# A change to a kernel

A Trainium2 kernel in raw Bass. Each change is traced through the code before it is run; then its result is given, and at the end why.

## The inputs

From the reference program:

~~~python
D_MODEL = 1024
BATCH = 1
SEQ = 512
DEPTH = 1
MEM_TOKENS = 256
D_FF = 2816
NORM_EPS = 1e-6
GDN_HEADS = 4
GDN_HEAD_DIM = 128
GDN_WIDTH = GDN_HEADS * GDN_HEAD_DIM
GDN_CONV = 4
GDN_CHUNK = 64
MOBA_HEADS = 4
MOBA_HEAD_DIM = 64
MOBA_WIDTH = MOBA_HEADS * MOBA_HEAD_DIM
MOBA_BLOCK = 256
MOBA_TOPK = 3
MOBA_Q_BLOCK = 128
MEM_HEADS = 4
MEM_HEAD_DIM = 64
MEM_WIDTH = MEM_HEADS * MEM_HEAD_DIM
D_MIX = GDN_WIDTH + MOBA_WIDTH + MEM_WIDTH
IN_SPLITS = (GDN_WIDTH, GDN_WIDTH, GDN_WIDTH, GDN_WIDTH, GDN_HEADS, GDN_HEADS,
             MOBA_WIDTH, MOBA_WIDTH, MOBA_WIDTH, MEM_WIDTH)
kernel_name = "hymba_gdn_moba_macaron_layer"
_drawn_inputs = setup_inputs
def setup_inputs(seed: int = 0) -> dict:
    key = jax.random.key(seed)
    ks = jax.random.split(key, 24)
    f32 = jnp.float32
    L = DEPTH
    d_in = sum(IN_SPLITS)
    def dense(k, fan_in, fan_out):
        return jax.random.normal(k, (L, fan_in, fan_out), f32) * fan_in ** -0.5
    def gain(k, n):
        return 1.0 + 0.02 * jax.random.normal(k, (L, n), f32)
    dt = jnp.exp(jax.random.uniform(ks[8], (L, GDN_HEADS), f32, math.log(1e-3), math.log(1e-1)))
    return {
        "x": jax.random.normal(ks[0], (BATCH, SEQ, D_MODEL), f32),
        "mem": jax.random.normal(ks[1], (BATCH, MEM_TOKENS, D_MODEL), f32),
        "ffn1_norm": gain(ks[2], D_MODEL),
        "ffn1_w_gate": dense(ks[3], D_MODEL, D_FF),
        "ffn1_w_up": dense(ks[4], D_MODEL, D_FF),
        "ffn1_w_down": dense(ks[5], D_FF, D_MODEL),
        "mix_norm": gain(ks[6], D_MODEL),
        "w_in": dense(ks[7], D_MODEL, d_in),
        "gdn_conv_w": jax.random.normal(ks[9], (L, GDN_CONV, 3 * GDN_WIDTH), f32) * GDN_CONV ** -0.5,
        "gdn_a_log": jnp.log(jax.random.uniform(ks[10], (L, GDN_HEADS), f32, 1.0, 16.0)),
        "gdn_dt_bias": dt + jnp.log(-jnp.expm1(-dt)),
        "gdn_out_norm": gain(ks[11], GDN_HEAD_DIM),
        "moba_q_norm": gain(ks[12], MOBA_HEAD_DIM),
        "moba_k_norm": gain(ks[13], MOBA_HEAD_DIM),
        "mem_norm": gain(ks[14], D_MODEL),
        "w_mem_kv": dense(ks[15], D_MODEL, 2 * MEM_WIDTH),
        "mem_q_norm": gain(ks[16], MEM_HEAD_DIM),
        "mem_k_norm": gain(ks[17], MEM_HEAD_DIM),
        "w_out": dense(ks[18], D_MIX, D_MODEL),
        "ffn2_norm": gain(ks[19], D_MODEL),
        "ffn2_w_gate": dense(ks[20], D_MODEL, D_FF),
        "ffn2_w_up": dense(ks[21], D_MODEL, D_FF),
        "ffn2_w_down": dense(ks[22], D_FF, D_MODEL),
    }
def setup_inputs(seed=0):
    import zlib
    import numpy as np
    out = dict(_drawn_inputs(seed))
    spreads = {}
    factors = {'ffn1_norm': 5.773,
     'mix_norm': 4.022,
     'gdn_out_norm': 20.352,
     'moba_q_norm': 196.241,
     'moba_k_norm': 144.86,
     'mem_norm': 32.981,
     'mem_q_norm': 27.458,
     'mem_k_norm': 33.616,
     'ffn2_norm': 34.517}
    for name, (base, spread) in spreads.items():
        noise = np.random.default_rng([zlib.crc32(name.encode()), seed]).standard_normal(out[name].shape)
        drawn = base * np.exp(spread * noise) if base else spread * noise
        out[name] = __import__('jax').numpy.asarray(drawn.astype(out[name].dtype))
    for name, factor in factors.items():
        out[name] = (out[name] * factor).astype(out[name].dtype)
    return out
~~~

## The kernel

This version passes the check below. Parts that the changes do not touch are left out, as marked.

~~~python
from contextlib import ExitStack
import concourse.bass as bass
from concourse import mybir
F32 = mybir.dt.float32
F32R = mybir.dt.float32r
ALU = mybir.AluOpType
ACT = mybir.ActivationFunctionType
AX = mybir.AxisListType
P = 128
T = 512
NC_ = T // P
D = 1024
KD = D // P
M = 256
MC = M // P
FG = 2816 // 256
H = 4
DH = 64
EPS = 1e-6
SCALE = DH ** -0.5
LEVELS = 7
SLOPES = [2.0 ** (-8.0 * (h + 1) / H) for h in range(H)]
U_MEM = 2
PIECES = [0, 1, 2, 4, 6, 8]
NP = len(PIECES) - 1
ENDS = [PIECES.index(4) - 1, NP - 1]
PAIR = 512
U_IN = 10
MV = 256 + 8
U_OUT = U_IN + 12
U_FFN = [0, U_OUT + 4]
U_SECOND = [4, U_FFN[1] + 2]
RAW = 2
RING = 3
EARLY = 4
HALF = T // 2
K2 = KD // 2
PIECE = 512
SLOTS = RING * 4
CLASSIC = (3, 2)
FAST = tuple(FG - n for n in CLASSIC)
UNITS = U_SECOND[1] + 3 * (CLASSIC[1] - 1)
BODY = 18
POOLED = 14
USED = BODY * FAST[0] + 3
LAST_DOWN = tuple(BODY * n + 4 for n in FAST)
LATE = tuple((0, n - 1) for n in FAST)
F0 = FAST[0]
(T_B11, T_1, T_3, T_2, T_B21, T_B22, T_4) = range(7)
C_ID, C_UP, C_ONE, C_NEG, C_LEV = 0, P, 2 * P, 3 * P, 4 * P
C_IDC = C_LEV + (LEVELS - 1) * DH
C_REL = C_IDC + DH
C_SEL = C_REL + T
# ... lines 54 to 61 stand in the diff
S_DT = S_ALOG + H
S_N = S_DT + H
def build(nc, stream, fast_stream, x_in, mem_in, ab_in, small_in, const_in, out):
    with ExitStack() as ctx:
        arena_bytes = 208 * 1024
        arena = ctx.enter_context(nc.sbuf_tensor("arena", [P, (arena_bytes - 600) // 4], F32))
        base = (nc.sbuf_base - arena_bytes + 600 + 255) // 256 * 256
        cursor = [base]
        def place(name, shape, dt=F32, at=None):
            size = 4
            for n in shape[1:]:
                size *= n
            if at is None:
                at = cursor[0]
                cursor[0] += (size + 31) // 32 * 32
            return nc.alloc_sbuf_tensor_at(name, shape, dt, offset=at), at, at + (size + 31) // 32 * 32
        def operand(name, at):
            hi, _, low_at = place(f"{name}_hi", [P, K2, HALF], F32R, at=at)
            lo, _, _ = place(f"{name}_lo", [P, K2, HALF], F32R, at=low_at)
            total, _, _ = place(f"{name}_sum", [P, K2, HALF], at=low_at)
# ... lines 82 to 88 stand in the diff
        whi, whi_at, _ = place("whi", [P, RING, 2048], F32R)
        wlo, wlo_at, _ = place("wlo", [P, RING, 2048], F32R)
        rbc, _, _ = place("rbc", [P, T])
        cst, _, _ = place("cst", [P, C_N])
        small, _, _ = place("small", [P, S_N])
        rtm, _, _ = place("rtm", [P, 3, NC_])
        rmem, _, _ = place("rmem", [P, 2, MC])
        msq_, _, _ = place("stat_mean", [P, 48])
        root, _, _ = place("stat_root", [P, 48])
        newt, _, _ = place("stat_newton", [P, 48])
        inv0, _, _ = place("stat_inv", [P, 48])
        rqk, _, _ = place("rqk", [P, 8, NC_])
        ratt, _, _ = place("ratt", [P, 6, NC_, 2])
        rmk, _, _ = place("rmk", [P, MC, H])
        gain_qk, _, _ = place("gain_qk", [P, 2])
        gates, _, _ = place("gates", [P, 16, 16])
        picks, _, _ = place("picks", [P, 4], F32R)
        columns_, columns_at, _ = place("columns", [P, P])
        column_parts, _, _ = place("column_parts", [P, 2, 16], F32R, at=columns_at + 64 * 4)
        factor_parts, _, _ = place("factor_parts", [P, 2, 32], F32R, at=columns_at)
        rowmax, _, _ = place("rowmax", [P, 4])
        negmax, _, _ = place("negmax", [P, 4])
        rowsum, _, _ = place("rowsum", [P, 4])
        rowinv, _, _ = place("rowinv", [P, 4])
        cursor[0] = (cursor[0] + 255) // 256 * 256
        mid = cursor[0]
        qkv, _, _ = place("qkv", [P, 12, T])
        z, z_at, _ = place("z", [P, H, T])
        mq, _, _ = place("mq", [P, 2, T])
        mk, _, _ = place("mk", [P, 2, T])
        cq, cq_at, _ = place("cq", [P, 2, T])
        mv, _, _ = place("mv", [P, NC_, M])
        ck, _, _ = place("ck", [P, 2, M])
        cv, _, _ = place("cv", [P, MC, M])
        kt, kt_at, _ = place("kt", [P, NC_, H, P])
        pt, pt_at, _ = place("pt", [P, NC_, H, P])
        xt, xt_at, _ = place("xt", [P, NC_, H, P])
        dec, dec_at, _ = place("dec", [P, H, P])
        at_, at_at, _ = place("at", [P, 2, H, P])
        abr, _, _ = place("abr", [P, MV], at=dec_at)
        abhi, _, nxt = place("abhi", [P, MV], F32R, at=at_at)
        ablo, _, _ = place("ablo", [P, MV], F32R, at=nxt)
        _, spare, _ = place("spare", [P, T])
        top = cursor[0]
        assert top <= base + arena_bytes - 600, (top, base + arena_bytes)
        cin, _, nxt = place("cin", [P, 2, T + 4], at=kt_at)
        sqk, _, _ = place("sqk", [P, 4, T], at=xt_at)
        sqa, _, _ = place("sqa", [P, 4, T], at=z_at)
        blocks_, _, _ = place("blocks", [P, 2 * H, P], F32R, at=xt_at)
        blocks = blocks_[:, :, DH:P]
        pairs_pick, _, _ = place("pairs_pick", [P, 8, DH], F32R, at=z_at + 3 * T * 4)
# ... lines 140 to 147 left out
        mem_ptr, _, _ = place("mem_ptr", [P, 2, MC, P], at=xt_at + two)
# ... lines 149 to 151 left out
        rsb, _, nxt = place("rsb", [P, H, P], at=a_lo0)
        vsb, _, nxt = place("vsb", [P, H, P], at=nxt)
        state, _, _ = place("state", [P, 2, H, P], at=nxt)
        gbuf, _, nxt = place("gbuf", [P, 2, T], at=mid)
        raw_gate, _, _ = place("raw_gate", [P, 2048], at=nxt)
        hhi, _, nxt = place("hhi", [P, 4, T], F32R, at=nxt)
        hlo, _, nxt2 = place("hlo", [P, 4, T], F32R, at=nxt)
        sqx, _, _ = place("sqx", [P, KD, T], at=z_at)
        memx, _, nxt = place("memx", [P, KD, M], at=kt_at)
        memhi, _, nxt = place("memhi", [P, KD, M], F32R, at=nxt)
        memlo, _, nxt = place("memlo", [P, KD, M], F32R, at=nxt)
        memsq, _, _ = place("memsq", [P, KD, M], at=cq_at)
        warm, _, _ = place("warm", [P, P], F32R, at=mid)
        msum, _, _ = place("msum", [P, M], at=at_at + 3 * M * 4)
        p6_at = nxt2
        mksq, _, nxt2 = place("mksq", [P, 2, M], at=nxt2)
        ck_rows, _, _ = place("ck_rows", [P, MC, M], at=spare)
        assert nxt2 <= z_at
        ahi2, _, _ = place("ahi2", [P, KD, T], F32R, at=kt_at)
        alo2, _, _ = place("alo2", [P, KD, T], F32R, at=z_at)
        sqx2, _, nxt2 = place("sqx2", [P, KD, T], at=mid + 2 * T * 4)
        sum_hi, sum_lo, ones_r = ([place(f"sum{s}_{i}", [P, T], F32R, at=end - (KD - i) * T * 4)[0]
                                   for s, end in ((0, z_at + KD * T * 4), (2, nxt2))] for i in (1, 2, 7))
        x_hi, x_lo, x_sq = (ahi, ahi, ahi2), (alo, alo, alo2), (sqx, sqx, sqx2)
        p6, _, nxt2 = place("p6", [P, 2, HALF], at=p6_at)
        u2, _, nxt2 = place("u2", [P, 2, HALF], at=nxt2)
        assert nxt2 <= z_at
        EIGHT = 2 * K2 * HALF * 4
        t_at = [[z_at, z_at + EIGHT, z_at + 2 * EIGHT, a_hi0, a_hi0 + EIGHT, a_lo0, a_lo0 + EIGHT],
                [a_lo0, a_lo0 + EIGHT, cq_at, kt_at, kt_at + EIGHT, z_at, z_at + EIGHT]]
        tt = [[operand(f"t{j}_ffn{f}", t_at[f][j]) for j in range(7)] for f in range(2)]
        xn_at = [kt_at, a_hi0]
        x_norm = [place(f"xn_ffn{f}", [P, KD, T], at=xn_at[f])[0] for f in range(2)]
        raw_down = [place(f"raw_down{f}", [P, 2048], at=(kt_at + EIGHT, dec_at)[f])[0] for f in range(2)]
        sums = [[place(f"sums{f}_{g}", [P, 2048], at=(xt_at, xn_at[f])[g])[0] for g in range(2)] for f in range(2)]
        assert nxt <= top
        psum = [ctx.enter_context(nc.psum_tensor(f"bank{i}", [P, T], F32)) for i in range(8)]
        ident, upper = cst[:, C_ID:C_ID + P], cst[:, C_UP:C_UP + P]
        ones, negmask = cst[:, C_ONE:C_ONE + P], cst[:, C_NEG:C_NEG + P]
        headsel = cst[:, C_SEL:C_SEL + 2]
        def level(l):
            return cst[:, C_LEV + l * DH:C_LEV + (l + 1) * DH]
        def over_heads(ap):
            return ap.unsqueeze(1).broadcast_to([P, H, DH])
        def heads(bank):
            return psum[bank][:, :].rearrange("p (h t) -> p h t", h=H)
        def pairs_of(bank):
            return psum[bank][:, :].rearrange("p (j h t) -> p j h t", j=2, h=H)
        half = (slice(0, DH), slice(DH, P))
        def turned(q, r):
            return slice(P * q + DH * r, P * q + DH * r + DH)
        def product(q, r):
            return slice(M + P * r + DH * q, M + P * r + DH * q + DH)
        def y_out(j, q):
            return slice(P * j + DH * q, P * j + DH * q + DH)
        def s_out(j, q):
            return slice(M + P * j + DH * q, M + P * j + DH * q + DH)
# ... lines 209 to 215 stand in the diff
                m = min(n, SLOTS - at)
                yield at * PIECE, m * PIECE
                pos, n = pos + m, n - m
        def down_at(f, i):
            return BODY * i + (14 if i in LATE[f] else 8)
        def piece_at(f, i, q):
            return BODY * i + (q if q < 8 or i in LATE[f] else q + 4)
        def before_last(f):
            return U_SECOND[f] + 3 * (CLASSIC[f] - 2) + 1
        def in_ring(parts, at, n):
            return parts[:].rearrange("p s n -> p (s n)")[:, at:at + n]
        def raw_unit(u):
            return raw_gate[:] if u == EARLY else raw[:, u % RAW, :]
        def raw_of(f, g):
            return raw_down[f][:] if g == 2 else raw[:, (g + UNITS * f) % RAW, :]
        def x_block(f, j, l):
            return x_norm[f][:, K2 * j:K2 * (j + 1), HALF * l:HALF * (l + 1)]
        def t_source(f, j):
            return {T_B11: x_block(f, 0, 0), T_1: tt[f][T_1][2][:], T_3: x_block(f, 0, 1), T_2: tt[f][T_2][2][:],
                    T_B21: x_block(f, 1, 0), T_4: tt[f][T_4][2][:], T_B22: x_block(f, 1, 1)}[j]
        def quarters(tiles, b, i):
            q = tiles[:, 2 * b:2 * b + 2, :].rearrange("p a (l t) -> p (a l) t", l=2)
            return q[:, 0::3, :] if i == 0 else q[:, 1:3, :]
        def two(i):
            return gbuf[:, i, :].rearrange("p (l t) -> p l t", l=2)
        (G_A, G_B, G_NEG, G_EXP, G_LN, G_G, G_EB, G_BETA, G_GC, G_GL, G_GT, G_EG, G_EGL, G_ET,
         G_RKB, G_SR) = range(16)
        G_GK = G_EXP
        G_IRK, G_LB = G_NEG, G_SR
        def gate(n, m=1):
            return gates[:, n:n + m, :]
        def gate_hc(n):
            return gates[:, n, :].rearrange("p (h c) -> p h c", h=H)
        def gcol(n, h, c):
            return gates[:, n, h * NC_ + c:h * NC_ + c + 1]
        cst_in, tables_in, small_sem, out_done = (sem(n) for n in ("cst_in", "tables_in", "small_sem", "out_done"))
        gate_out = sem("gate_out")
        mem_sems = [sem(f"mem_in{i}") for i in range(2)]
        w0_in = [sem(f"w0_in{i}") for i in range(NP - 2)]
        half_in = [sem(f"half_in{i}") for i in range(2)]
        warm_ready = sem("warm_ready")
        piece_hi, piece_lo = sem("piece_hi"), sem("piece_lo")
        gain_ready, cv_raw = sem("gain_ready"), sem("cv_raw")
        x_sem = [sem(f"x_in{i}") for i in range(NP)]
        raw_in = [sem(f"raw_in{i}") for i in range(RAW)]
        w_hi, w_lo, w_used = sem("w_hi"), sem("w_lo"), sem("w_used")
        fast_in = [sem(f"fast_in{g}") for g in range(3)]
        xn_ready, t_sum, t_hi, t_lo, t2_lo = (sem(n) for n in ("xn_ready", "t_sum", "t_hi", "t_lo", "t2_lo"))
# ... lines 264 to 300 left out
            sem(n) for n in ("s_ps", "nm_ready", "exp_done", "pr_ready", "pt_ps", "pt_sb", "pv_done",
                             "yb_hi", "yb_lo"))
        ym_ready, ym_hi, ym_lo = sem("ym_ready"), sem("ym_hi"), sem("ym_lo")
        ks_ps, r_sb, v_ps, v_sb, o_ps, o_sb, kv_ps, s_upd = (
            sem(n) for n in ("ks_ps", "r_sb", "v_ps", "v_sb", "o_ps", "o_sb", "kv_ps", "s_upd"))
        o_rows, o_row_sb = sem("o_rows"), sem("o_row_sb")
        o_stat, ro_ready, obc_ps, y_tm, y_hi, y_lo = (
            sem(n) for n in ("o_stat", "ro_ready", "obc_ps", "y_tm", "y_hi", "y_lo"))
        ro_turned, ro_rows = sem("ro_turned"), sem("ro_rows")
        wo_ps, xo_added = sem("wo_ps"), sem("xo_added")
        def wslice(parts, u, k, c0, n, width):
            s = u % RING
            return parts[:, s, k * width + c0:k * width + c0 + n]
        LAST = LEVELS - 1
        def n_x(pair, l):
            return 2 * (LEVELS * pair + l)
        def n_b(pair, l):
            return LAST * pair + l
        def n_y(pair, l):
            return LAST * pair + l - 1
        STAT_BANKS = [(6, 7), (4, 5), (4, 5)]
        R_BANKS = [7, 5]
        PREP_BANKS = [(4, 5, 6), (4, 5, 6), (0, 6, 4), (1, 5, 0)]
        CONV_BANKS, CK_BANK = (4, 5), 7
        T_BANK, Y_BANKS = 4, (5, 6)
        SCORE_BANKS, TURN_BANKS = (2, 3), (7, 0)
        SCAN_BANK, O_BANKS, STAT_BANK = 1, (0, 0, 4, 4), 6
        def first_piece(i):
            k0, k1, u = PIECES[i], PIECES[i + 1], PIECES[i] // 4
            c0 = PAIR * (k0 - 4 * u)
            return u, c0, c0 + PAIR * (k1 - k0), i - sum(e < i for e in ENDS)
        def in_bank(q):
            return q % 4 if q < 12 else q % 2 if q < 23 else 1
        NM = 2 * NC_
        def stat_row(i):
            return (4, 5, 0, 1, 2, 3)[i]
        def n_turn(p):
            return NM + p if p < 4 else NM + 4 + 2 * (p - 4)
        block = ctx.enter_context(nc.Block())
        @block.sync
        def _(sp):
            def part(u, c0, c1, done):
                sp.dma_start(raw_unit(u)[:, c0:c1], stream[u:u + 1, :, c0:c1].rearrange("o p n -> (o p) n")
                             ).then_inc(done, 16)
            def unit(u):
                sp.dma_start(raw_unit(u), stream[u:u + 1, :, :].rearrange("o p n -> (o p) n")
                             ).then_inc(raw_in[u % RAW], 16)
            for i in range(NP):
# ... lines 349 to 355 stand in the diff
            part(2, 0, 1024, half_in[0])
            part(2, 1024, 2048, raw_in[0])
            sp.dma_start(cst[:, 0:C_LEV], const_in[:, 0:C_LEV]).then_inc(cst_in, 16)
            sp.dma_start(cst[:, C_SEL:C_N], const_in[:, C_SEL:C_N]).then_inc(cst_in, 16)
            sp.wait_ge(w_lo, 2)
            part(3, 0, 1024, half_in[1])
            part(3, 1024, 2048, raw_in[1])
            sp.wait_ge(w_hi, U_MEM + 1)
            unit(EARLY)
            sp.dma_start(abr[:], ab_in).then_inc(tables_in, 16)
            sp.dma_start(cst[:, C_LEV:C_SEL], const_in[:, C_LEV:C_SEL]).then_inc(tables_in, 16)
            def fast(f, i, g):
                n = (3 * F0 + 1) * f + 3 * i + g
                sp.dma_start(raw_of(f, g), fast_stream[n:n + 1, :, :].rearrange("o p n -> (o p) n")
                             ).then_inc(fast_in[g], 16)
            def ffn_units(f):
                for i in range(FAST[f]):
                    for g in range(2):
                        if i == 0:
                            sp.wait_ge(w_lo, before_last(f) + 1 + g)
                        else:
                            sp.wait_ge(f_lo, POOLED * (F0 * f + i - 1) + (11, 14)[g])
                        fast(f, i, g)
                    if i > 0:
                        sp.wait_ge(f_down_lo, (F0 + 1) * f + i)
                    elif f == 0:
                        sp.wait_ge(t_lo, 5)
                        sp.wait_ge(t_sum, 4)
                    fast(f, i, 2)
                sp.wait_ge(f_down_lo, (F0 + 1) * f + FAST[f])
                n = (3 * F0 + 1) * f + 3 * FAST[f]
                sp.dma_start(raw_of(f, 2), fast_stream[n:n + 1, :, :].rearrange("o p n -> (o p) n")
                             ).then_inc(fast_in[2], 16)
            for u in range(EARLY + 1, U_IN):
                sp.wait_ge(w_lo, u + 1 - RAW)
                unit(u)
            ffn_units(0)
            for u in range(U_IN, UNITS):
                if u < U_IN + RAW:
                    sp.wait_ge(f_lo, POOLED * (F0 - 1) + (11, 14)[u % RAW])
                else:
                    sp.wait_ge(w_lo, u + 1 - RAW)
                unit(u)
            ffn_units(1)
            for d in range(KD - 1):
                sp.wait_ge(x_added, 2 * KD * FG - KD + d + 1)
                sp.dma_start(out[:, d, :], x[:, d, :]).then_inc(out_done, 16)
            d = KD - 1
            for c0, c1 in ((0, HALF), (HALF, T)):
                sp.wait_ge(x_added, 2 * KD * FG + (c0 > 0))
                sp.dma_start(out[:, d, c0:c1], x[:, d, c0:c1]).then_inc(out_done, 16)
            sp.wait_ge(out_done, 16 * (KD + 1))
# ... lines 408 to 436 left out
                            nc.gpsimd.tensor_tensor(tt[f][T_2][1][:], t_source(f, T_2), tt[f][T_2][0][:].bitcast(F32),
                                                    ALU.subtract).then_inc(t2_lo, 1)
            def last_down_low(f):
                pool.wait_ge(f_hi, (BODY * F0 + 4) * f + LAST_DOWN[f])
                (ring_at, n), = places(LAST_DOWN[f], 4)
                nc.gpsimd.tensor_tensor(in_ring(wlo, ring_at, n), raw_down[f][:], in_ring(whi, ring_at, n).bitcast(F32),
                                        ALU.subtract).then_inc(f_down_lo, 1)
            for u in range(EARLY, U_IN):
                split(u)
            ffn_low(0)
            last_down_low(0)
            def masks(pair, l):
                if l == 0:
                    pool.wait_ge(at_ready, 4 * pair + 4)
                    if pair == 1:
                        pool.wait_ge(w_used, U_OUT)
                elif l == 1:
                    pool.wait_ge(bt_ps, pair + 1)
                else:
                    pool.wait_ge(y_ps, n_y(pair, l - 1) + 1)
                mask = level(l).unsqueeze(1).broadcast_to([P, 2 * H, DH])
                nc.gpsimd.tensor_tensor(bm[pair][:].rearrange("p j h t -> p (j h) t"),
                                        at_[:, :, :, 0:DH].rearrange("p j h t -> p (j h) t"), mask,
                                        ALU.mult).then_inc(b_ready, 1)
            pool.wait_ge(tables_in, 32)
            for u in range(U_IN, U_IN + 11):
                if u == U_IN:
                    pool.wait_ge(h_lo, 2 * FG)
                elif u == U_IN + 1:
                    pool.wait_ge(sum_ready, 2)
                split(u)
            masks(0, 0)
            masks(0, 1)
            split(U_IN + 11)
            masks(0, 2)
            masks(0, 3)
            split(U_OUT)
            masks(0, 4)
            masks(0, 5)
            split(U_OUT + 1)
            for l in range(LAST):
                masks(1, l)
            pool.wait_ge(pv_done, 2 * NM)
            for u in range(U_OUT + 2, UNITS):
                split(u)
            ffn_low(1)
            last_down_low(1)
# ... lines 484 to 490 stand in the diff
                    act.wait_ge(f_used, BODY * (F0 - 1) + 11)
                elif u == U_IN + 1:
                    act.wait_ge(w_used, U_IN)
                elif u >= RING:
                    act.wait_ge(w_used, u + 1 - RING)
                A.activation(whi[:, u % RING, :], raw_unit(u), ACT.Copy).then_inc(w_hi, 1)
            def sqrt(n, width, c0=0):
                act.wait_ge(mean_ready, n + 1)
                A.activation(root[:, c0:c0 + width], msq_[:, c0:c0 + width], ACT.Sqrt).then_inc(root_ready, 1)
            def wide_root(stage, n):
                act.wait_ge(mean_ready, n + 1)
                A.activation(x_sq[stage][:, 4, :], psum[STAT_BANKS[stage][1]][:], ACT.Sqrt).then_inc(root_ready, 1)
            def x_parts(stage, gain, ready, unit=None):
                for d in range(KD):
                    if d == 3 and unit is not None:
                        weight_hi(unit)
                    ready(d)
                    x_high(stage, gain, d)
                    x_square(stage, d)
            def part_hi(u, c0, c1, landed, count, done):
                act.wait_ge(landed, count)
                A.activation(whi[:, u % RING, c0:c1], raw_unit(u)[:, c0:c1], ACT.Copy).then_inc(done, 1)
            def x_high(stage, gain, d):
                A.activation(x_hi[stage][:, d, :], x[:, d, :], ACT.Copy, scale=col(gain + d)).then_inc(a_hi, 1)
            def x_square(stage, d):
                A.activation(x_sq[stage][:, d, :], x[:, d, :], ACT.Square).then_inc(sq_ready, 1)
            for i in range(NP):
                u, c0, c1, n = first_piece(i)
                if i in ENDS:
# ... lines 520 to 527 stand in the diff
                        act.wait_ge(a_hi, 1)
                    x_high(0, S_G1, d)
                if i > 0:
                    for d in range(PIECES[i - 1], PIECES[i]):
# ... lines 532 to 537 stand in the diff
                act.wait_ge(mem_sems[i], 16)
                for k in range(4 * i, 4 * i + 4):
                    A.activation(memhi[:, k, :], memx[:, k, :], ACT.Copy, scale=col(S_GMEM + k)).then_inc(mem_hi, 1)
                if i == 1:
                    act.wait_ge(w_used, 1)
                part_hi(2 + i, 0, 1024, half_in[i], 16, piece_hi)
                part_hi(2 + i, 1024, 2048, raw_in[i], 32, w_hi)
            for a in range(2):
                act.wait_ge(gate_done, a + 1)
                A.activation(gbuf[:, a, :], psum[a][:], ACT.Copy).then_inc(gate_out, 1)
            A.activation(memsq[:, :, :], memx[:, :, :], ACT.Square).then_inc(mem_sq, 1)
            act.wait_ge(tables_in, 32)
            A.activation(abhi[:], abr[:], ACT.Copy).then_inc(ab_hi, 1)
            weight_hi(EARLY)
            wide_root(0, 0)
            act.wait_ge(ck_ps, 2)
            for c in range(MC):
                A.activation(ck_rows[:, c, :], psum[4 + c][:, 0:M], ACT.Copy).then_inc(ck_raw, 1)
                A.activation(mksq[:, c, :], psum[4 + c][:, 0:M], ACT.Square).then_inc(ck_sq, 1)
            def silu_scaled_gate(f, unit):
                for a in range(2):
                    act.wait_ge(gate_scaled, 2 * CLASSIC[0] * f + 2 * unit + a + 1)
                    gate_silu = psum[a] if 0 < unit < CLASSIC[f] - 1 else gbuf[:, a, :]
                    A.activation(gate_silu[:], gbuf[:, a, :], ACT.Silu).then_inc(silu_done, 1)
            def hidden_high(f, unit):
                for a in range(2):
                    act.wait_ge(h_done, 2 * FG * f + 2 * unit + a + 1)
                    if f == 0 and unit == 0 and a == 0:
                        act.wait_ge(w_lo, EARLY + 1)
                    A.activation(hhi[:, 2 * (unit % 2) + a, :], gbuf[:, a, :], ACT.Copy).then_inc(h_hi, 1)
            def t_high(f, j):
                if j == T_B11:
                    act.wait_ge(xn_ready, KD * f + K2)
                elif j in (T_1, T_3, T_2):
                    act.wait_ge(t_sum, 4 * f + j)
                elif j == T_4:
                    act.wait_ge(t_sum, 4 * f + 4)
                else:
                    act.wait_ge(xn_ready, KD * f + KD)
                    act.wait_ge(w_used, before_last(f) + 1)
                A.activation(tt[f][j][0][:], t_source(f, j), ACT.Copy).then_inc(t_hi, 1)
            def pieces_high(f, i, q, n):
                if i == FAST[f]:
                    pos = LAST_DOWN[f]
                    g, src, at = 2, "raw", 0
                    act.wait_ge(fast_in[2], 16 * ((F0 + 1) * f + FAST[f] + 1))
                else:
                    pos = down_at(f, i) if q == 14 else piece_at(f, i, q)
# ... lines 586 to 705 left out
            x_parts(1, S_GM, lambda d: act.wait_ge(x_added, KD * (FG - 1) + d + 1))
# ... lines 707 to 826 left out
            A.activation(rowmax[:], small[:, S_ALOG:S_ALOG + H], ACT.Exp).then_inc(g_act, 1)
# ... lines 828 to 959 left out
            x_parts(2, S_G2, lambda d: act.wait_ge(xo_added, d + 1), U_OUT + 5)
# ... lines 961 to 965 left out
        def _(dve):
# ... lines 967 to 993 left out
            def x_stat(stage, n):
                dve.wait_ge(sq_ready, KD * (stage + 1))
                sum_tiles(x_sq[stage], sum_ready)
                dve.wait_ge(stat_done, stage + 1)
                mean(n, psum[STAT_BANKS[stage][0]][:, 0:NC_], msq_[:, 0:NC_], 1.0 / D)
                rsqrt(n, NC_, rtm[:, stage, :], rtm_ready)
                dve.wait_ge(rtm_ready, 1)
                mem_norms()
                dve.wait_ge(rbc_ps, 1)
                V.tensor_copy(rbc[:], psum[STAT_BANKS[stage][1]][:]).then_inc(r_ready, 1)
                dve.wait_ge(r_ready, stage + 1)
            def x_stat_wide(stage, n):
                sq, b = x_sq[stage], stage // 2
                total, wide = (psum[bank][:] for bank in STAT_BANKS[stage])
                dve.wait_ge(sq_ready, KD * (stage + 1))
                link(V.tensor_tensor(sq[:, 0:4, :], sq[:, 0:4, :], sq[:, 4:8, :], ALU.add))
                if stage == 0:
                    dve.wait_ge(cst_in, 32)
                link(V.tensor_copy(ones_r[b][:, 0:P], ones))
                link(V.tensor_tensor(sq[:, 0:2, :], sq[:, 0:2, :], sq[:, 2:4, :], ALU.add))
                if stage == 0:
                    mem_low(0, 4)
                    part_lo(2, 0, 1024, piece_hi, NP - 1, piece_lo)
                    part_lo(2, 1024, 2048, w_hi, 3, w_lo)
                    mem_low(4, 8)
                    part_lo(3, 0, 1024, piece_hi, NP, piece_lo)
                    part_lo(3, 1024, 2048, w_hi, 4, w_lo)
                link(V.tensor_tensor(wide, sq[:, 0, :], sq[:, 1, :], ALU.add))
                link(V.tensor_copy(sum_hi[b][:], wide))
                V.tensor_tensor(sum_lo[b][:], wide, sum_hi[b][:].bitcast(F32), ALU.subtract).then_inc(sum_ready, 1)
                dve.wait_ge(sum_ready, stage + 1)
                dve.wait_ge(stat_done, stage + 1)
                mean(n, total, wide, 1.0 / D)
                dve.wait_ge(root_ready, n + 1)
                link(V.reciprocal(sq[:, 5, :], sq[:, 4, :]))
                link(V.scalar_tensor_tensor(out=total, in0=wide, scalar=-0.5, in1=sq[:, 5, :],
                                            op0=ALU.mult, op1=ALU.mult))
                link(V.tensor_tensor(total, total, sq[:, 5, :], ALU.mult))
                V.scalar_tensor_tensor(out=(wide, rbc[:])[b], in0=total, scalar=1.5, in1=sq[:, 5, :], op0=ALU.add,
                                       op1=ALU.mult).then_inc(r_ready, 1)
                dve.wait_ge(r_ready, stage + 1)
            def part_lo(u, c0, c1, split, count, done):
                dve.wait_ge(split, count)
                V.tensor_tensor(wlo[:, u % RING, c0:c1], raw_unit(u)[:, c0:c1],
                                whi[:, u % RING, c0:c1].bitcast(F32), ALU.subtract).then_inc(done, 1)
            def mem_low(k0, k1):
                for k in range(k0, k1):
                    dve.wait_ge(mem_hi, k + 1)
# ... lines 1042 to 1048 stand in the diff
                u, c0, c1, n = first_piece(i)
                if i in ENDS:
# ... lines 1051 to 1060 stand in the diff
                V.tensor_reduce(msum[:, :], memsq[:, :, :].rearrange("p k m -> p m k"), AX.X,
                                ALU.add).then_inc(mem_sum, 1)
            def mem_norms():
                dve.wait_ge(mem_stat, 1)
                mean(2, psum[7][:, 0:MC], msq_[:, 0:MC], 1.0 / D)
                rsqrt(2, MC, rmem[:, 0, :], rm_ready)
                dve.wait_ge(rm_ready, 1)
                for c in range(MC):
                    V.tensor_scalar(cv[:, c, :], cv[:, c, :], rmem[:, 0, c:c + 1], None, ALU.mult).then_inc(cv_ready, 1)
                link(V.tensor_tensor(rmem[:, 1, :], rmem[:, 0, :], rmem[:, 0, :], ALU.mult))
                by_head = rmem[:, 0:2, :].unsqueeze(3).broadcast_to([P, 2, MC, H])
                link(V.scalar_tensor_tensor(out=msq_[:, 0:4 * MC].rearrange("p (c h) -> p c h", c=MC), in0=rmk[:],
                                            scalar=1.0 / DH, in1=by_head[:, 1, :, :], op0=ALU.mult, op1=ALU.mult))
                mean(3, msq_[:, 0:4 * MC], msq_[:, 0:4 * MC], 1.0)
                rsqrt(3, 4 * MC, rmk[:].rearrange("p c h -> p (c h)"), dve_chain)
                links[0] += 1
                dve.wait_ge(dve_chain, links[0])
                link(V.tensor_tensor(rmk[:], rmk[:], by_head[:, 0, :, :], ALU.mult))
            def ck_scale():
                dve.wait_ge(ck_raw, MC)
                rows = ck_rows[:].rearrange("p c (h d) -> p (c h) d", h=H)
                V.tensor_tensor(rows, rows, rmk[:].rearrange("p c h -> p (c h)").unsqueeze(2).broadcast_to(
                    [P, MC * H, DH]), ALU.mult).then_inc(rmk_ready, 2)
            def ck_finish():
                dve.wait_ge(ckbc_ps, 1)
                V.tensor_scalar(ck[:].rearrange("p j t -> p (j t)"), psum[CK_BANK][:], gain_qk[:, 1:2], None,
                                ALU.mult).then_inc(ck_ready, 1)
            def gate_scale(f, unit):
                n = 2 * FG * f + 2 * unit
                for a in range(2):
                    dve.wait_ge(gate_done, 2 * CLASSIC[0] * f + 2 * unit + a + 1)
                    if n >= 2:
                        dve.wait_ge(h_hi, n + a - 1)
                        dve.wait_ge(h_lo, n + a - 1)
                    product, r = psum[a], rbc
                    if n == 0:
                        dve.wait_ge(gate_out, a + 1)
                        product, r = gbuf[:, a, :], psum[R_BANKS[0]]
                    V.tensor_tensor(gbuf[:, a, :], product[:], r[:], ALU.mult).then_inc(gate_scaled, 1)
            def hidden(f, unit, low=True):
                n, c = 2 * FG * f + 2 * unit, 2 * CLASSIC[0] * f + 2 * unit
                for a in range(2):
                    dve.wait_ge(silu_done, n + a + 1)
                    r = psum[R_BANKS[f]] if unit == 0 else rbc
                    gate_silu = psum[a] if 0 < unit < CLASSIC[f] - 1 else gbuf[:, a, :]
                    V.tensor_tensor(gbuf[:, a, :], gate_silu[:], r[:], ALU.mult).then_inc(silu_scaled, 1)
                for a in range(2):
                    dve.wait_ge(up_done, c + a + 1)
# ... lines 1109 to 1118 left out
            def normalize(f):
                gain = (S_G1, S_G2)[f]
# ... lines 1121 to 1309 left out
            for d in range(KD):
                ffn_add(KD * (FG - 1), d)
                if d >= 1:
                    x_low(1, S_GM, d - 1)
            x_low(1, S_GM, KD - 1)
# ... lines 1315 to 1321 left out
            def conv(q):
# ... lines 1323 to 1326 left out
                w = S_CONV + 4 * q
# ... lines 1328 to 1349 left out
            def mv_evacuate(c):
# ... lines 1351 to 1354 left out
                V.scalar_tensor_tensor(out=gate_hc(G_A)[:, :, c], in0=tile[:, M:M + H], scalar=rtm[:, 1, c:c + 1],
                                       in1=small[:, S_DT:S_DT + H], op0=ALU.mult, op1=ALU.add).then_inc(dve_chain, 1)
# ... lines 1357 to 1419 left out
            def mem_norm():
# ... lines 1421 to 1563 left out
            mem_norm()
# ... lines 1565 to 1726 left out
            for d in range(KD):
                dve.wait_ge(wo_ps, d + 1)
                V.tensor_tensor(x[:, d, :], x[:, d, :], psum[4 + d % 4][:], ALU.add).then_inc(xo_added, 1)
                if d >= 1:
                    x_low(2, S_G2, d - 1)
            x_low(2, S_G2, KD - 1)
# ... lines 1733 to 1742 left out
        def _(pe):
# ... lines 1744 to 1967 left out
            def in_part(q, n, a, k0, k1):
                if k0 == 0 and n >= 6:
                    pe.wait_ge(w_lo, U_IN + n + 1)
                if k0 == 0 and q >= 4:
                    pe.wait_ge(p_evac, q - 3 if q < 12 else q - 1 if q < 24 else q)
                for k in range(k0, k1):
                    i = split_product(psum[in_bank(q)][:], wparts(U_IN + n, k, a * P, P, 256),
                                      (ahi[:, k, :], alo[:, k, :]), k, KD - 1, used=n >= 2 and a == 0 and k == 0)
                if k1 == KD:
# ... lines 1977 to 1979 left out
            def mv_part(c, k0, k1):
                q = 12 + c
                if k0 == 0:
# ... lines 1983 to 1985 left out
                for k in range(k0, k1):
# ... lines 1987 to 1990 left out
                if k1 == KD:
# ... lines 1992 to 2510 left out
def constants():
    import numpy as np
    i = np.arange(P)
    c = np.zeros((P, C_N), np.float32)
    c[:, C_ID:C_ID + P] = np.eye(P)
    c[:, C_UP:C_UP + P] = i[:, None] <= i[None, :]
    c[:, C_ONE:C_ONE + P] = 1.0
    c[:, C_NEG:C_NEG + P] = np.where(i[:, None] <= i[None, :], 0.0, -1e30)
# ... lines 2519 to 2525 left out
    rel = np.arange(T)[None, :] - (T - P) - i[:, None]
    c[:, C_REL:C_REL + T] = np.where(rel <= 0, rel, -1e30)
    c[:, C_SEL] = i < DH
    c[:, C_SEL + 1] = i >= DH
    r = np.where(i < 64, i % 16, -64)[:, None]
    decay = np.where((i >= 64) & (i < 96), i % 16, -64)[:, None]
    keys = (i // 16 % 2 == 1)[:, None]
    n = np.arange(4)[None, :]
    c[:, C_BLK:C_BLK + 4] = ((r >= 0) & (r % 8 // 2 == n)) | (decay // NC_ == n)
    c[:, C_PICK:C_PICK + 4] = (decay >= 0) & (decay % NC_ == n)
    pairs = (r // 8 == n // 2) & (r % 2 == n % 2)
    c[:, C_PICK + 4:C_PICK + 8] = pairs & keys
    c[:, C_PICK + 8:C_PICK + 12] = pairs & ~keys
    return c
def columns(w, start, n):
    return w[:, start:start + n].reshape(KD, P, n).transpose(1, 0, 2).reshape(P, KD * n)
def kernel(**inputs):
    import numpy as np
    import concourse.bacc as bacc
    from concourse.bass_utils import run_bass_kernel_spmd
    a = {k: np.ascontiguousarray(v) for k, v in inputs.items()}
    def ffn_units(n, g, u, d):
        def down(i):
            return d[256 * i:256 * (i + 1)].reshape(2, P, D).transpose(1, 0, 2).reshape(P, 2 * D)
        units = [columns(w, 0, 256) for w in (g, u)]
        for i in range(1, n):
            units += [columns(g, 256 * i, 256), columns(u, 256 * i, 256), down(i - 1)]
        return units
    def fast_units(n, g, u, d):
        def blocks(w, i):
            b = w[:, 256 * i:256 * (i + 1)].reshape(2, K2, P, 2, P)
            return np.stack([b[1, :, :, 0], b[1, :, :, 1], b[0, :, :, 1], b[0, :, :, 0]]).transpose(2, 0, 1, 3).reshape(
                P, 2 * D)
        def down(i):
            return d[256 * i:256 * (i + 1)].reshape(2, P, 2, 512).transpose(1, 2, 0, 3).reshape(P, 2 * D)
        units = []
        for i in range(n, FG):
            units += [blocks(g, i), blocks(u, i), down(i - 1)]
        return units + [down(FG - 1)]
    w_in, w_out, w_kv = a["w_in"][0], a["w_out"][0], a["w_mem_kv"][0]
    starts = [2824, 2056, 2312, 1536, 1792]
    mv_ab = np.concatenate([w_in[:, 2568:2824], w_in[:, 2048:2056]], axis=1).reshape(KD, P, MV)
    mv_unit = np.zeros((P, 2048), np.float32)
    mv_unit[:, :(KD - 1) * MV] = mv_ab[:KD - 1].transpose(1, 0, 2).reshape(P, (KD - 1) * MV)
    first = ffn_units(CLASSIC[0], a["ffn1_w_gate"][0], a["ffn1_w_up"][0], a["ffn1_w_down"][0])
    both = np.stack([w.reshape(P, KD, 256) for w in first[:2]], axis=2).reshape(P, 2, 2048)
    units = [both[:, 0], both[:, 1]] + [w_kv[DH * 8 * i:DH * 8 * (i + 1)].reshape(4, P, 2 * M).transpose(1, 0, 2).reshape(P, 8 * M)
                         for i in range(2)] + first[2:]
    units += [columns(w_in, 256 * i, 256) for i in range(6)] + [mv_unit]
    units += [columns(w_in, s, 256) for s in starts]
    units += [columns(w_out, 256 * i, 256) for i in range(4)]
    units += ffn_units(CLASSIC[1], a["ffn2_w_gate"][0], a["ffn2_w_up"][0], a["ffn2_w_down"][0])
# ... lines 2578 to 2584 stand in the diff
    fast = [x for f, n in enumerate(("ffn1", "ffn2"))
            for x in fast_units(CLASSIC[f], *(a[f"{n}_w_{k}"][0] for k in ("gate", "up", "down")))]
# ... lines 2587 to 2593 stand in the diff
        "const_in": constants(),
    }
    arrays = {k: np.ascontiguousarray(v) for k, v in arrays.items()}
    nc = bacc.Bacc("TRN2", target_bir_lowering=False, num_devices=1)
    args = [nc.dram_tensor(k, v.shape, F32, kind="ExternalInput").ap() for k, v in arrays.items()]
    args.append(nc.dram_tensor("out", (P, KD, T), F32, kind="ExternalOutput").ap())
    build(nc, *args)
    got = run_bass_kernel_spmd(nc, [arrays], core_ids=[0]).results[0]["out"]
    return got.transpose(1, 0, 2).reshape(D, T).T.reshape(1, T, D)
~~~

## The check

Each version is built for the chip and then run in the instruction-level simulator with its race detector on. The run must end, and the outputs must be finite and agree with the reference within bounds. A version can fail by a data race, a semaphore race, a deadlock, NaN or inf, wrong values, a read of memory that it has not written, or a refusal by the build. The simulator fills memory that was never written with NaN and refuses most reads of bytes that still belong to an earlier tile.

## Change 1, to the kernel above

~~~diff
--- before.py
+++ after.py
@@ -54,8 +54,8 @@
 C_BLK = C_SEL + 2
 C_PICK = C_BLK + 4
 C_N = C_PICK + 12
-S_G1, S_GM, S_G2, S_GMEM = 0, KD, 2 * KD, 3 * KD
-S_CONV = 4 * KD
+S_G1, S_GM, S_G2, S_GMEM = -KD, 0, KD, 2 * KD
+S_CONV = 3 * KD
 S_OG = S_CONV + 12 * 4
 S_MQ, S_MK, S_CQ, S_CK = S_OG + 1, S_OG + 2, S_OG + 3, S_OG + 4
 S_ALOG = S_OG + 5
@@ -82,7 +82,8 @@
             return hi, lo, total
         def sem(name):
             return ctx.enter_context(nc.semaphore(name))
-        x, _, _ = place("x", [P, KD, T])
+        xg, xg_at, _ = place("xg", [P, KD + KD * T])
+        x, _, _ = place("x", [P, KD, T], at=xg_at + KD * 4)
         ahi, a_hi0, _ = place("ahi", [P, KD, T], F32R)
         alo, a_lo0, _ = place("alo", [P, KD, T], F32R)
         raw, _, _ = place("raw", [P, RAW, 2048])
@@ -209,7 +210,7 @@
         def step(bank):
             return psum[bank][:, M:T].rearrange("p (j q t) -> p j q t", j=2, q=2)
         def col(c):
-            return small[:, c:c + 1]
+            return small[:, c:c + 1] if c >= 0 else xg[:, KD + c:KD + c + 1]
         def places(pos, n):
             while n:
                 at = (PIECE // 128 + pos) % SLOTS
@@ -349,7 +350,9 @@
                 k0, k1 = PIECES[i], PIECES[i + 1]
                 u, c0, c1, n = first_piece(i)
                 part(u, c0, c1, raw_in[u] if i in ENDS else w0_in[n])
-                sp.dma_start(x[:, k0:k1, :], x_in[:, k0:k1, :]).then_inc(x_sem[i], 16)
+                x0, x1 = KD + k0 * T if k0 else 0, KD + k1 * T
+                sp.dma_start(xg[:, x0:x1], x_in[:, x0:x1]).then_inc(x_sem[i], 16)
+            sp.dma_start(small[:], small_in).then_inc(small_sem, 16)
             for i in range(2):
                 sp.dma_start(memx[:, 4 * i:4 * i + 4, :], mem_in[:, 4 * i:4 * i + 4, :]).then_inc(mem_sems[i], 16)
             sp.wait_ge(w_lo, 1)
@@ -484,7 +487,6 @@
         @block.scalar
         def _(act):
             A = nc.scalar
-            A.dma_start(small[:], small_in).then_inc(small_sem, 16)
             def weight_hi(u):
                 act.wait_ge(raw_in[u % RAW], u // RAW * 16 + 16)
                 if u == U_IN:
@@ -520,8 +522,6 @@
                     part_hi(u, c0, c1, raw_in[u], 16, w_hi)
                 else:
                     part_hi(u, c0, c1, w0_in[n], 16, piece_hi)
-                if i == 0:
-                    act.wait_ge(small_sem, 16)
                 act.wait_ge(x_sem[i], 16)
                 for d in range(max(PIECES[i], 1), PIECES[i + 1]):
                     if d == 1:
@@ -532,6 +532,7 @@
                         x_square(0, d)
             for d in range(PIECES[NP - 1], KD):
                 x_square(0, d)
+            act.wait_ge(small_sem, 16)
             A.activation(gain_qk[:, 0:1], col(S_MQ), ACT.Copy, scale=col(S_MK)).then_inc(gain_ready, 1)
             A.activation(gain_qk[:, 1:2], col(S_CQ), ACT.Copy, scale=col(S_CK)).then_inc(gain_ready, 1)
             for i in range(2):
@@ -1042,7 +1043,6 @@
                     V.scalar_tensor_tensor(out=memlo[:, k, :], in0=memx[:, k, :], scalar=col(S_GMEM + k),
                                            in1=memhi[:, k, :].bitcast(F32), op0=ALU.mult,
                                            op1=ALU.subtract).then_inc(mem_lo, 1)
-            dve.wait_ge(small_sem, 16)
             dve.wait_ge(x_sem[0], 16)
             V.tensor_scalar(x_hi[0][:, 0, :], x[:, 0, :], col(S_G1), None, ALU.mult).then_inc(a_hi, 1)
             for i in range(NP):
@@ -1051,10 +1051,9 @@
                     part_lo(u, c0, c1, w_hi, u + 1, w_lo)
                 else:
                     part_lo(u, c0, c1, piece_hi, n + 1, piece_lo)
-                if i == 0:
-                    dve.wait_ge(small_sem, 16)
                 for d in range(PIECES[i], PIECES[i + 1]):
                     x_low(0, S_G1, d)
+            dve.wait_ge(small_sem, 16)
             dve.wait_ge(gain_ready, 2)
             def mem_sums():
                 dve.wait_ge(mem_sq, 1)
@@ -2578,7 +2577,7 @@
     def per_partition(v):
         return v.reshape(-1, P).T
     small = np.concatenate(
-        [per_partition(a[n][0]) for n in ("ffn1_norm", "mix_norm", "ffn2_norm", "mem_norm")]
+        [per_partition(a[n][0]) for n in ("mix_norm", "ffn2_norm", "mem_norm")]
         + [a["gdn_conv_w"][0].reshape(4, 12, P).transpose(2, 1, 0).reshape(P, 48), a["gdn_out_norm"][0][:, None]]
         + [np.concatenate([a[n][0]] * 2)[:, None] for n in ("moba_q_norm", "moba_k_norm", "mem_q_norm", "mem_k_norm")]
         + [np.broadcast_to(a[n], (P, H)) for n in ("gdn_a_log", "gdn_dt_bias")], axis=1)
@@ -2587,7 +2586,8 @@
     arrays = {
         "stream": np.stack(units),
         "fast_in": np.stack(fast),
-        "x_in": a["x"][0].T.reshape(KD, P, T).transpose(1, 0, 2),
+        "x_in": np.concatenate([per_partition(a["ffn1_norm"][0]),
+                                a["x"][0].T.reshape(KD, P, T).transpose(1, 0, 2).reshape(P, KD * T)], axis=1),
         "mem_in": a["mem"][0].T.reshape(KD, P, M).transpose(1, 0, 2),
         "ab_in": mv_ab[KD - 1],
         "small_in": small,
~~~

### Trace

1. The diff, hunk by hunk.
 - Constants: `S_G1` becomes -8, `S_GM` 0, `S_G2` 8, `S_GMEM` 16, `S_CONV` 24. Later offsets and `S_N` fall by 8.
 - Placement: new `xg` `[P, 8 + 4096]`; `x` becomes an alias 32 bytes into it.
 - `col(c)`: a negative c reads `xg[:, 8 + c]`.
 - SP: x DMAs write column ranges of `xg` from a 2-D `x_in`; `small` is loaded from SP after them.
 - ACT: its `small` DMA is removed; the `small_sem` wait moves from the `i == 0` trip to just before `gain_qk`.
 - DVE: two `small_sem` waits are removed, one is added before the `gain_ready` wait.
 - Host: `ffn1_norm` leaves `small` and is put in front of each row of `x_in`.

2. Sizes. Old `S_OG` was 32+48 = 80, `S_ALOG` 85, `S_DT` 89, `S_N` 93. New: `S_OG` 72, `S_ALOG` 77, `S_DT` 81, `S_N` 85. The host concatenation is 3*8 + 48 + 1 + 4 + 8 = 85 columns, in the order mix, ffn2, mem, conv, out norm, four gains, a_log, dt_bias. That matches `S_GM` 0, `S_G2` 8, `S_GMEM` 16, `S_CONV` 24, `S_OG` 72, `S_MQ` 73 and on. The DMA `small[:]` from `small_in` therefore has equal shapes.

3. Space. `x` took 16384 bytes; `xg` takes 4*4104 = 16416 = 513*32, so the cursor gains 32. `small` took 372 rounded to 384; now 340 rounded to 352, a loss of 32. Everything from `ahi` up to `small` moves up 32 bytes, everything after `small` keeps its address, and `mid` is the same. `top` is unchanged, so the assertion still holds.

4. Does any tensor laid at a shifted base now run into a neighbour? Tiles based on `a_hi0` and `a_lo0` move with `ahi` and `alo`: the ffn0 operands at `a_hi0`, `a_hi0 + EIGHT`, `a_lo0`, `a_lo0 + EIGHT` are 8192 bytes each and fill exactly the two 16384-byte buffers. `rsb`, `vsb` and `state` take 2048+2048+4096 = 8192 bytes from `a_lo0`. Tiles based on `mid`, `z_at`, `kt_at`, `xt_at` and `dec_at` have not moved. Starts remain multiples of 32, above the 4-byte alignment that the Trainium skill's SBUF page asks of an fp32 operand.

5. The alias. `x` starts at `xg_at + 32` and ends at `xg_at + 32 + 16384` = `xg_at + 16416`, which is the end of `xg` and the start of `ahi`. Element `x[:, d, t]` is `xg` column 8 + 512d + t. The explicit `at` leaves the cursor alone, so nothing else gets those bytes. The gain columns 0..7 lie outside `x`, so `x_added` and `xo_added` writers do not touch them.

6. The x DMAs. `x0, x1 = KD + k0 * T if k0 else 0, KD + k1 * T` parses as a pair whose first member is conditional.
 - i=0: k 0..1, columns 0:520, gains and tile 0.
 - i=1: k 1..2, columns 520:1032.
 - i=2: k 2..4, 1032:2056.
 - i=4, last: k 6..8, 3080:4104.
 The ranges meet without gap or overlap, and the end is the tensor's width. Host `x_in` is `[P, 8]` beside `[P, 4096]`, where the transposed array flattens to k*512 + t, the same order. `per_partition` gives `[P, 8]` with column k holding channels 128k + p, matching x's tiling. Both sides are dense runs in the last dim with 128 partitions in dim 0, so the access patterns are legal for the DMA.

7. `col` for the first norm. `col(S_G1 + d)` with d=0 gives c=-8, `xg[:, 0:1]`; d=3 gives -5, `xg[:, 3:4]`; d=7 gives -1, `xg[:, 7:8]`. `col(S_GM)` is c=0, so it takes `small[:, 0:1]`; the boundary is right. `A.activation(..., scale=col(gain + d))` receives a `[P, 1]` fp32 SBUF operand as before.

8. ACT order. Could ACT read a gain before its DMA lands? In trip i=0, `act.wait_ge(x_sem[i], 16)` stands outside the d loop, and range(max(0,1), 1) is empty. Trip 1 then waits `x_sem[1]` and runs d=1, with `act.wait_ge(a_hi, 1)` in front. So `x_sem[0]` at its full 16 has been met before every `x_high(0, ...)`, and by the DMA page of the Trainium skill the full 16 means that all data has landed. The gains d=1..7 all came with DMA 0. Closed by the trip-0 wait.

9. DVE order. `dve.wait_ge(x_sem[0], 16)` precedes `V.tensor_scalar(x_hi[0][:, 0, :], x[:, 0, :], col(S_G1), ...)`; tile 0 and gain 0 are both in that DMA. In the following loop `x_low(0, S_G1, d)` reads gain d, already covered by the same wait. Its body is left out, but its x tiles 1..7 were ordered without `small_sem` before too: that semaphore was raised only by the `small` DMA, and only the gain operand depended on it.

10. Remaining readers of `small`.
 - ACT: before the moved wait there are only `part_hi`, `x_high(0, ...)` and `x_square`, none of which reads `small`. Then come the wait, `gain_qk` with `S_MQ`..`S_CK`, then `memhi` with `col(S_GMEM + k)`, and later `S_ALOG`.
 - DVE: `mem_low` is called in `x_stat_wide` stage 0. The printed setup code runs the new `dve.wait_ge(small_sem, 16)` straight after the first loop, before `mem_sums` is even defined; the function body needs `mem_hi`, which ACT raises only after its own `small_sem` wait. The `S_DT` read in `mv_evacuate` is later still.
 - `gain_ready` reaches 2 once ACT passes `small_sem`, so the DVE wait can be met.

11. Deadlock or semaphore trouble from moving the load to SP? SP issues five weight parts, five x parts and `small` with no wait before any of them; `sp.wait_ge(w_lo, 1)` comes after. `small_sem` gets a single +16 and is waited at 16; each `x_sem[i]` likewise gets one. ACT's wait for `small_sem` depends on no increment of ACT or DVE. No cycle and no shared count arises.

12. Users in omitted lines. `normalize(f)` takes `gain = (S_G1, S_G2)[f]`; its further lines are left out. Used through `col(gain + d)`, f=0 goes to `xg` and f=1 to `small`. A direct slice of `small` with -8 would be wrong, but no printed line does that, and every printed gain read uses `col`. `conv` uses `w = S_CONV + 4 * q`: q=0 gives 24, q=11 gives 68..71, just below `S_OG` 72; consistent. The SP output DMAs still read `x[:, d, :]`, matching the 3-D `out`.

13. Weighing. The riskiest new access is the gain read from `xg[:, 0:8]` on ACT and DVE without `small_sem`; it is closed on ACT by the `x_sem[0]` wait of trip 0 and on DVE by `dve.wait_ge(x_sem[0], 16)`. Layout, sizes, host order and the late `small` waits all agree. What remains is the unprinted body of `normalize`. The forecast is that the version passes.

Verdict before the run: it passes the check (chance of passing: 92 in 100).

### Result

The version read memory that it had not written, or went out of bounds.

~~~text
RuntimeError: Attempt to read data for sbuf tensor x_50 (id: 8) accessed memory that's potentially conflicting with
  - xg_49 (line 77, 
~~~

## Trying a fix

The message names two SBUF tensors: `x_50` (id 8) is the one being read, and `xg_49`, created at line 77 inside `place`, holds the conflicting bytes; the text is cut after that. Change 1 allocates `xg`, then a second tensor `x` at `xg_at + KD * 4`. The new `sp.dma_start(xg[:, x0:x1], ...)` writes the bytes as `xg`. The first readers, such as `V.tensor_scalar(x_hi[0][:, 0, :], x[:, 0, :], ...)` and `x_high`, ask for them as `x`, which never wrote them, so they still belong to `xg`. Step 5 checked only the addresses. The repair must give writer and readers one tensor. Making `x` a view of `xg` does that and keeps the joint DMA; writing through `x` could not include the gains. No other printed line of the change adds an aliased tensor.

~~~diff
--- before.py
+++ after.py
@@ -83,6 +83,6 @@
         def sem(name):
             return ctx.enter_context(nc.semaphore(name))
-        xg, xg_at, _ = place("xg", [P, KD + KD * T])
-        x, _, _ = place("x", [P, KD, T], at=xg_at + KD * 4)
+        xg, _, _ = place("xg", [P, KD + KD * T])
+        x = xg[:, KD:KD + KD * T].rearrange("p (k t) -> p k t", k=KD)
         ahi, a_hi0, _ = place("ahi", [P, KD, T], F32R)
         alo, a_lo0, _ = place("alo", [P, KD, T], F32R)
~~~

With the view, DMA, gain reads, tile reads and residual writes all name `xg`, so no ownership changes between two tensors. The view starts at column 8 and steps 512 per tile, the same bytes as before; the space total and semaphore counts stay put. The risk is an omitted line that needs `x` as a tensor handle, or a fault after the first read. Printed uses only slice `x`, and the kernel already slices rearranged views elsewhere, so a pass is likely. Chance of passing: 90 in 100.

The patched version passed the check.

The patched version passed the check, so the one-line view is enough; it was not run on a chip. It only quiets the check, by giving the bytes one owner: the DMAs, reads and writes that the program does on those bytes are the same as before the patch. It adds no wait, keeps the joint DMA and the same addresses, and gives up no part of the change. The try guessed that no left-out line needs `x` as a tensor handle, and the pass bears that out.

## Why change 1 failed

The deciding rule is in the stated check: most reads of bytes that still belong to another tile are refused. The simulator applies it per tensor, even where the reader's addresses are right and its waits are met. Before the change `x` was its own tensor and SP's DMA wrote `x[:, k0:k1, :]`, so writer and reader shared one owner. By the code, full `x_sem` waits precede the printed first-norm reads; the body of `x_low` is left out.

On a chip. Only the checker objects to this; by the code and the pages no harm to the result on a chip follows (not run).

The trace in hindsight. Step 5 went wrong. It says "The explicit `at` leaves the cursor alone, so nothing else gets those bytes", and treats the alias as a matter of space and address. It never asks through which tensor the bytes are written and through which they are read. Step 6 then follows the DMA into `xg` by its column ranges, and steps 8 and 9 follow the reads and close on the semaphore alone. `place` ends in `nc.alloc_sbuf_tensor_at(...)`, which makes a separate tensor on each call, and the diff leaves no DMA that writes `x`. Those two printed facts, with the check's ownership rule, were enough to forecast the refusal. Step 13 named the gain columns `xg[:, 0:8]` as the riskiest access; those are written and read through one tensor. Its "What remains is the unprinted body of `normalize`" was false too, since the mismatch stood in printed lines. The offsets, byte sums and DMA ranges in steps 2, 3, 4 and 6 hold, and the patched version keeps them.

To carry over. When bytes are written through one tensor and read through another placed over them, check that each read uses the tensor through which its bytes were last written, or a view of it; for most reads, matching addresses and a correct wait do not satisfy this checker.
